# A change to a kernel

A Trainium2 kernel in Tile for eight cores. Each change is traced through the code before it is run; then its result is given, and at the end why.

## The inputs

From the reference program:

~~~python
D_MODEL = 1024
BATCH = 1
SEQ = 512
DEPTH = 2
N_MIXERS = 4
EXPAND = 2
D_INNER = EXPAND * D_MODEL
NORM_EPS = 1e-6
ROPE_THETA = 10000.0
Q_BLOCK = 128
A_HEADS = 16
A_HEAD_DIM = D_INNER // A_HEADS
A_IDX_HEADS = 16
A_IDX_DIM = 64
A_TOPK_MAX = 256
A_SPLITS = (A_HEADS * A_HEAD_DIM, A_HEAD_DIM, A_HEAD_DIM, A_IDX_HEADS * A_IDX_DIM, A_IDX_DIM, A_IDX_HEADS, D_INNER)
B_HEADS = 16
B_HEAD_DIM = D_INNER // B_HEADS
B_CONFIGS = ((128, 1), (512, 4), (2048, 16))
C_HEADS = 8
C_QK_DIM = D_MODEL // C_HEADS
C_V_DIM = D_INNER // C_HEADS
C_CHUNK = 128
C_SPLITS = (C_HEADS * C_QK_DIM, C_HEADS * C_QK_DIM, D_INNER, D_INNER)
D_HEADS = 16
D_K_DIM = D_INNER // D_HEADS
D_V_DIM = D_INNER // D_HEADS
D_CHUNK = 64
kernel_name = "hybrid_dsa_dilated_retnet_hgrn2_trunk"
_drawn_inputs = setup_float32
def setup_float32(seed: int = 0) -> dict:
    key = jax.random.key(0)
    ks = jax.random.split(key, 13)
    a_cols = sum(A_SPLITS)
    c_cols = sum(C_SPLITS)
    na, nb_, nc, nd = (_n_layers_of(m) for m in range(N_MIXERS))
    def w(k, shape, fan_in):
        return jax.random.normal(k, shape, jnp.float32) * (fan_in ** -0.5)
    return {
        "x": jax.random.normal(ks[0], (BATCH, SEQ, D_MODEL), jnp.float32),
        "norm_g": 1.0 + 0.02 * jax.random.normal(ks[1], (DEPTH, D_MODEL), jnp.float32),
        "final_g": 1.0 + 0.02 * jax.random.normal(ks[2], (D_MODEL,), jnp.float32),
        "a_w_in": w(ks[3], (na, D_MODEL, a_cols), D_MODEL),
        "a_w_out": w(ks[4], (na, D_INNER, D_MODEL), D_INNER),
        "b_w_in": w(ks[5], (nb_, D_MODEL, 4 * D_INNER), D_MODEL),
        "b_w_out": w(ks[6], (nb_, D_INNER, D_MODEL), D_INNER),
        "c_w_in": w(ks[7], (nc, D_MODEL, c_cols), D_MODEL),
        "c_w_out": w(ks[8], (nc, D_INNER, D_MODEL), D_INNER),
        "d_w_in": w(ks[9], (nd, D_MODEL, 4 * D_INNER), D_MODEL),
        "d_w_out": w(ks[10], (nd, D_INNER, D_MODEL), D_INNER),
        "hgrn_lb_logits": 0.5 * jax.random.normal(ks[11], (DEPTH, D_INNER), jnp.float32),
    }
def setup_float32(seed=0):
    import zlib
    import numpy as np
    out = dict(_drawn_inputs(seed))
    spreads = {}
    factors = {'norm_g': 4.63, 'final_g': 2.786}
    for name, (base, spread) in spreads.items():
        noise = np.random.default_rng([zlib.crc32(name.encode()), seed]).standard_normal(out[name].shape)
        drawn = base * np.exp(spread * noise) if base else spread * noise
        out[name] = __import__('jax').numpy.asarray(drawn.astype(out[name].dtype))
    for name, factor in factors.items():
        out[name] = (out[name] * factor).astype(out[name].dtype)
    return out
def setup_inputs():
    return {k: jnp.asarray(v).astype(jnp.bfloat16) for k, v in setup_float32(0).items()}
~~~

## The kernel

This version passes the check below.

~~~python
import numpy as np
import ml_dtypes
import concourse.bass as bass
from concourse import mybir
F32 = mybir.dt.float32
F16 = mybir.dt.float16
BF = mybir.dt.bfloat16
ALU = mybir.AluOpType
ACT = mybir.ActivationFunctionType
AX = mybir.AxisListType
G = [list(range(8))]
ET = mybir.EngineType
ENG = {ET.PE, ET.Activation, ET.DVE, ET.Pool}
NR = 5
WS = 1024.0
def input_shard_spec():
    return {}
def _tables():
    f = (10000.0 ** (-np.arange(0, 128, 2) / 128.0)).astype(np.float32)
    t = np.arange(512).astype(np.float32)
    ang = (t[:, None] * f[None, :]).astype(np.float32)
    c = np.cos(ang.astype(np.float64)).astype(np.float32)
    s = np.sin(ang.astype(np.float64)).astype(np.float32)
    ci, si = c[:, ::2] / WS, s[:, ::2] / WS
    own = np.zeros((8, 64, 244), np.float32)
    qrot = np.zeros((8, 128, 2, 64), np.float32)
    cm = np.zeros((8, 64, 512), np.float32)
    i = np.arange(64)
    kap = np.arange(512)
    tk = 8 * (16 * (kap // 128) + kap % 16) + (kap % 128) // 16
    for r in range(8):
        tt = 8 * i + r
        own[r, :, 0:64] = c[tt]
        own[r, :, 64:128] = s[tt]
        own[r, :, 128:160] = ci[tt]
        own[r, :, 160:192] = si[tt]
        own[r, :, 192:200] = np.arange(1, 9)
        own[r, :, 208:211] = [384.5, 384.5, 257.5]
        for a in range(NR):
            w = 4.0 ** -(a + 1)
            own[r, :, 211 + 3 * a:214 + 3 * a] = np.arange(1, 4) * (w / 4 - w)
            own[r, :, 226 + 3 * a:229 + 3 * a] = w
        own[r, :, 241:244] = np.array([0.25, 0.5, 0.75]) - 2.0 ** -13 / 3
        own[r, :, 200] = np.where(tt < 128, -1e29, 1e38)
        qrot[r, 0:64, 0] = c[tt].T
        qrot[r, 64:128, 0] = c[tt].T
        qrot[r, 0:64, 1] = s[tt].T
        qrot[r, 64:128, 1] = -s[tt].T
        cm[r] = np.where(tk[None, :] <= tt[:, None], 0.0, -1e30)
    tn = (8 * i[None, :] + np.arange(8)[:, None]).reshape(-1)
    iqrot = np.zeros((128, 2, 512), np.float32)
    for p in range(128):
        j = p % 32
        iqrot[p, 0] = ci[tn, j]
        iqrot[p, 1] = si[tn, j] if p < 64 else -si[tn, j]
    rot1 = np.zeros((128, 2, 512), np.float16)
    for p in range(128):
        rot1[p, 0] = c[tk, p % 64]
        rot1[p, 1] = s[tk, p % 64]
    b1 = np.zeros((128, 2, 512), np.float16)
    tau = tk[:128]
    for blk in range(4):
        d = 128 * (3 - blk) + tau[:, None] - tau[None, :]
        m = (d >= 0) * ((d <= 128).astype(int) + (d % 4 == 0) + (d % 16 == 0))
        v = np.where(m > 0, np.log(np.maximum(m, 1)), -60000.0)
        b1[:, 0, blk * 128:(blk + 1) * 128] = v
        b1[:, 1, (3 - blk) * 128:(4 - blk) * 128] = v.T
    misc = np.zeros((128, 776), np.float32)
    for b in range(4):
        for r in range(8):
            for il in range(16):
                p = r * 16 + il
                misc[16 * b + il, b * 128 + p] = 1.0
                misc[p, 512 + b * 64 + 16 * b + il] = 1.0
                misc[p, 768 + r] = 1.0
    bf = ml_dtypes.bfloat16
    return dict(own=own, qrot=qrot, cm=cm.astype(bf), iqrot=iqrot, rot1=rot1, b1=b1, misc=misc.astype(bf), ident=np.eye(128).astype(bf))
def kernel(tc, ins, outs):
    nc = tc.nc
    V, S, P, T, Q = nc.vector, nc.scalar, nc.gpsimd, nc.tensor, nc.sync
    tb = {k: nc.inline_tensor(v, name="tb_" + k) for k, v in _tables().items()}
    x = ins["x"][0]
    aw = ins["a_w_in"][0].rearrange("(k p) c -> p k c", p=128)
    awo = ins["a_w_out"][0].rearrange("(h p) c -> p h c", p=128)
    bw = ins["b_w_in"][0].rearrange("(k p) (g c) -> p k g c", p=128, g=4)
    bwo = ins["b_w_out"][0].rearrange("(h p) c -> p h c", p=128)
    out = outs[0][0]
    with tc.sbuf_pool(name="sb", bufs=1) as sb, tc.sbuf_pool(name="wk", bufs=2) as wk, \
            tc.psum_pool(name="ps", bufs=6) as ps, tc.psum_pool(name="pacc", bufs=2) as pacc:
        def bank(shape=(128, 512), dt=F32, name="p"):
            return ps.tile(list(shape), dt, tag="p", name=name)
        def abank(shape=(128, 512), dt=F32, name="o"):
            return pacc.tile(list(shape), dt, tag="o", name=name)
        share = {"fa0": "xT", "fa1": "xh", "wikf": "sz1x", "wqk": "xin", "q1": "wq", "q2": "wz", "sz1": "zz", "sqj": "zz", "hgd0": "iqrot", "hgd1": "th",
                 "sz": "xT", "Sm": "iqa", "below": "iqb", "r1": "iqd", "rz": "iqr", "od0": "wiqh", "od1": "wiql", "fo": "xo",
                 "cs": "qd", "vT1": "qst", "v1": "zd", "htok": "wq", "h2": "zz", "qh10": "kall", "pTa": "xin1", "pTb": "wkv",
                 "m0": "wik", "m1": "wikh", "m2": "wikl", "e00": "xoh", "e01": "iqh", "e10": "iql", "e11": "vall",
                 "qh00": "Wh", "qh01": "Wl", "qh11": "kc", "dg10": "Sn", "dg11": "junk", "oz10": "mb", "oz11": "cm",
                 "self_": "wiq", "selb": "wiqp", "qsw": "iqr", "iqp": "wiqh", "qr": "wiql", "oz": "wiq", "b1": "zst"}
        def st(shape, dt, name):
            return sb.tile(list(shape), dt, name=name, tag=share.get(name, name))
        def gate(tile_ap, dep_ap):
            P.tensor_copy(tile_ap, dep_ap)
        idb = st([128, 128], BF, "idb")
        gl = st([16, 128], BF, "gl")
        xo = st([64, 1024], BF, "xo")
        own = st([64, 244], F32, "own")
        xin = st([128, 4, 1024], BF, "xin")
        wkv = st([128, 8, 256], BF, "wkv")
        wik = st([128, 8, 80], BF, "wik")
        wiq = st([128, 8, 128], BF, "wiq")
        iqrot = st([128, 2, 512], F32, "iqrot")
        qrot = st([128, 2, 64], F32, "qrot")
        misc = st([128, 776], BF, "misc")
        cm = st([64, 512], BF, "cm")
        wq = st([128, 8, 256], BF, "wq")
        wz = st([128, 8, 256], BF, "wz")
        xr = x.rearrange("(a p) d -> p a d", p=128)
        Q.dma_start(out=idb[:], in_=tb["ident"][:, :])
        Q.dma_start(out=xin[:, :, 0:512], in_=xr[:, :, 0:512])
        Q.dma_start(out=gl[:], in_=ins["norm_g"][:, :].rearrange("l (k p) -> (l k) p", p=128))
        pid = Q.partition_id()
        Q.dma_start(out=wiq[:], in_=aw[:, :, bass.ds(pid * 128 + 2304, 128)])
        Q.dma_start(out=xo[:], in_=x.rearrange("(i c) d -> c i d", c=8)[bass.ds(pid, 1), :, :].rearrange("c i d -> (c i) d"))
        Q.dma_start(out=wik[:], in_=aw[:, :, 3328:3408])
        Q.dma_start(out=xin[:, :, 512:1024], in_=xr[:, :, 512:1024])
        Q.dma_start(out=wkv[:], in_=aw[:, :, 2048:2304])
        Q.dma_start(out=own[:], in_=tb["own"][bass.ds(pid, 1), :, :].rearrange("c i d -> (c i) d"))
        Q.dma_start(out=iqrot[:], in_=tb["iqrot"][:, :, :])
        Q.dma_start(out=wq[:], in_=aw[:, :, bass.ds(pid * 256, 256)])
        Q.dma_start(out=misc[:], in_=tb["misc"][:, :])
        Q.dma_start(out=wz[:], in_=aw[:, :, bass.ds(pid * 256 + 3408, 256)])
        Q.dma_start(out=cm[:], in_=tb["cm"][bass.ds(pid, 1), :, :].rearrange("c i d -> (c i) d"))
        Q.dma_start(out=qrot[:], in_=tb["qrot"][bass.ds(pid, 1), :, :, :].rearrange("c p a i -> (c p) a i"))
        id16 = st([128, 128], F16, "id16")
        idf = st([64, 64], F32, "idf")
        onesb = st([128, 128], BF, "onesb")
        ones16 = st([128, 128], F16, "ones16")
        onesf = st([128, 128], F32, "onesf")
        mhalf = st([128, 1], F32, "mhalf")
        wrm = st([128, 512], F16, "wrm")
        def warm(n):
            pw = bank()
            for _ in range(n):
                T.matmul(pw[:], ones16[:], wrm[:], start=True, stop=True)
        sq = st([64, 1024], F32, "sqj")
        ssq = st([64, 1], F32, "ssq")
        ms = st([64, 1], F32, "ms")
        rst = st([64, 1], F32, "rst")
        xoT = st([128, 8, 64], F16, "xoT")
        xoh = st([128, 8, 64], F16, "xoh")
        xT = st([128, 8, 8, 64], F16, "xT")
        xh = st([128, 8, 8, 64], F16, "xh")
        gf = st([128, 2, 8], F32, "gf")
        gs = st([128, 8], F32, "gs")
        wiqh = st([128, 8, 128], F16, "wiqh")
        wiql = st([128, 8, 128], F16, "wiql")
        wiqp = st([128, 8, 128], BF, "wiqp")
        wikf = st([128, 8, 80], F32, "wikf")
        wikh = st([128, 8, 80], F16, "wikh")
        wikl = st([128, 8, 80], F16, "wikl")
        with tc.manual_schedule(engines=ENG):
            P.memset(ones16[:], 1.0)
            P.memset(wrm[:], 0.0)
            P.memset(mhalf[:], -0.5)
            P.tensor_copy(id16[:], idb[:])
            P.tensor_copy(idf[:], idb[0:64, 0:64])
            P.memset(onesf[:], 1.0)
            warm(6)
            def xpose(k):
                px = bank([128, 512], BF)
                for a in range(4):
                    T.transpose(px[:, a * 128:(a + 1) * 128], xin[:, a, k * 128:(k + 1) * 128], idb[:])
                S.copy(xT[:, k, :, :], px[:].rearrange("p (i c) -> p c i", c=8))
            for k in range(4):
                xpose(k)
            pg = bank([128, 16], BF)
            T.transpose(pg[:], gl[:], idb[0:16, 0:16])
            V.tensor_copy(gf[:].rearrange("p l k -> p (l k)"), pg[:])
            V.tensor_scalar(gs[:], gf[:, 0, :], WS, None, ALU.mult)
            for t in range(2):
                P.tensor_copy(wiqp[:].rearrange("p k (t h j) -> p k t h j", t=2, h=2)[:, :, t, :, :], wiq[:].rearrange("p k (h t j) -> p k t h j", h=2, t=2)[:, :, t, :, :])
            P.tensor_tensor(wikf[:], wik[:], gs[:].unsqueeze(2).to_broadcast([128, 8, 80]), ALU.mult)
            P.tensor_copy(wikh[:], wikf[:])
            P.tensor_tensor(wikl[:], wikf[:], wikh[:], ALU.subtract)
            pxo = bank([128, 8, 64], BF)
            for k in range(8):
                T.transpose(pxo[:, k, :], xo[:, k * 128:(k + 1) * 128], idb[0:64, 0:64])
            warm(9)
            S.copy(xoT[:], pxo[:])
            S.activation(sq[:], xo[:], ACT.Square, accum_out=ssq[:])
            for k in range(8):
                V.tensor_scalar(wiqh[:, k, :], wiqp[:, k, :], gs[:, k:k + 1], None, ALU.mult)
                V.scalar_tensor_tensor(wiql[:, k, :], wiqp[:, k, :], gs[:, k:k + 1], wiqh[:, k, :], ALU.mult, ALU.subtract)
            V.tensor_scalar(ms[:], ssq[:], 1.0 / 1024, 1e-6, ALU.mult, ALU.add)
            P.tensor_tensor(rst[:], ms[:], mhalf[0:64, :], ALU.pow)
            V.tensor_tensor(xoh[:], xoT[:], gf[:, 0, :].unsqueeze(2).to_broadcast([128, 8, 64]), ALU.mult)
            piq = abank()
            def iqmm(k):
                for j, w_ in enumerate((wiqh, wiql)):
                    T.matmul(piq[:], w_[:, k, :], xT[:, k, :, :], start=(k == 0 and j == 0), stop=(k == 7 and j == 1))
            for k in range(4, 8):
                xpose(k)
            for k in range(4):
                iqmm(k)
            pk2 = bank([64, 80])
            n = 0
            for k in range(8):
                for w_ in (wikh, wikl):
                    T.matmul(pk2[:], xoT[:, k, :], w_[:, k, :], start=(n == 0), stop=(n == 15))
                    n += 1
            pk = bank([64, 256])
            for k in range(8):
                T.matmul(pk[:], xoh[:, k, :], wkv[:, k, :], start=(k == 0), stop=(k == 7))
            for k in range(4, 8):
                iqmm(k)
            iwr = st([64, 16], F32, "iwr")
            S.mul(iwr[:], pk2[:, 64:80], 1.0 / WS)
            ro = st([64, 192], F32, "ro")
            V.tensor_scalar(ro[:], own[:, 0:192], rst[:], None, ALU.mult)
            dg = st([64, 64], F32, "dg")
            V.tensor_scalar(dg[:], idf[:], rst[:], None, ALU.mult)
            P.memset(onesb[:], 1.0)
            for k in range(6, 8):
                P.tensor_scalar(xh[:, k, :, :], xT[:, k, :, :], gf[:, 0, k:k + 1], None, ALU.mult)
            self_ = st([64, 4, 128], F32, "self_")
            P.tensor_copy(self_[:], misc[0:64, 0:512].rearrange("p (b q) -> p b q", b=4))
            def rope_tok(dst, src, cos, sin, d, nm):
                ta = st([64, 2 * d], F32, nm + "a")
                tb_ = st([64, 2 * d], F32, nm + "b")
                cb = cos.unsqueeze(1).to_broadcast([64, 2, d])
                V.tensor_tensor(ta[:].rearrange("p (t j) -> p t j", t=2), src.rearrange("p (t j) -> p t j", t=2), cb, ALU.mult)
                V.tensor_tensor(tb_[:, 0:d], src[:, d:2 * d], sin, ALU.mult)
                V.tensor_tensor(tb_[:, d:2 * d], src[:, 0:d], sin, ALU.mult)
                V.tensor_tensor(dst[:, 0:d], ta[:, 0:d], tb_[:, 0:d], ALU.subtract)
                V.tensor_tensor(dst[:, d:2 * d], ta[:, d:2 * d], tb_[:, d:2 * d], ALU.add)
            ikr = st([64, 64], F32, "ikr")
            rope_tok(ikr, pk2[:, 0:64], ro[:, 128:160], ro[:, 160:192], 32, "ri")
            kst = st([64, 3, 128], F16, "kst")
            V.memset(kst[:, 2, 64:128], 0.0)
            rope_tok(kst[:, 0, :], pk[:, 0:128], ro[:, 0:64], ro[:, 64:128], 64, "rk")
            V.tensor_copy(kst[:, 1, 0:64], ikr[:])
            V.tensor_copy(kst[:, 1, 64:128], ikr[:])
            V.tensor_tensor(kst[:, 2, 0:64], ikr[:], kst[:, 1, 0:64], ALU.subtract)
            vst = st([64, 128], F16, "vst")
            V.tensor_scalar(vst[:], pk[:, 128:256], rst[:], 0.5, ALU.mult, ALU.mult)
            for k in range(3):
                S.activation(xh[:, k, :, :], xT[:, k, :, :], ACT.Copy, scale=gf[:, 0, k:k + 1])
            pkt = bank([128, 3, 64], F16)
            for a in range(3):
                T.transpose(pkt[:, a, :], kst[:, a, :], id16[0:64, 0:64])
            kT = st([128, 3, 64], F16, "kT")
            S.copy(kT[:], pkt[:])
            prr = bank([128, 64])
            T.matmul(prr[:], onesf[0:64, :], dg[:], start=True, stop=True)
            piw = bank([128, 4, 16])
            for b in range(4):
                T.matmul(piw[:, b, :], self_[:, b, :], iwr[:], start=True, stop=True)
            rrow = st([128, 64], F32, "rrow")
            for k in range(3, 6):
                S.activation(xh[:, k, :, :], xT[:, k, :, :], ACT.Copy, scale=gf[:, 0, k:k + 1])
            ta = st([128, 512], F32, "iqa")
            tb2 = st([128, 512], F32, "iqb")
            iqr = st([128, 512], F32, "iqr")
            iqh = st([128, 8, 64], F16, "iqh")
            iql = st([128, 8, 64], F16, "iql")
            V.tensor_tensor(ta[:], piq[:], iqrot[:, 0, :], ALU.mult)
            V.tensor_tensor(tb2[0:64, :], piq[64:128, :], iqrot[64:128, 1, :], ALU.mult)
            V.tensor_tensor(tb2[64:128, :], piq[0:64, :], iqrot[0:64, 1, :], ALU.mult)
            V.tensor_tensor(iqr[:], ta[:], tb2[:], ALU.add)
            S.copy(iqh[:].rearrange("p c i -> p (c i)"), iqr[:])
            S.copy(rrow[:], prr[:])
            V.tensor_tensor(iql[:].rearrange("p c i -> p (c i)"), iqr[:], iqh[:].rearrange("p c i -> p (c i)"), ALU.subtract)
            iwm = st([128, 4, 2, 8], F32, "iwm")
            V.tensor_tensor(iwm[:], piw[:].rearrange("p b (r g) -> p b g r", g=2),
                            misc[:, 768:776].unsqueeze(1).unsqueeze(1).to_broadcast([128, 4, 2, 8]), ALU.mult)
            iwp = st([128, 4, 2], F32, "iwp")
            V.tensor_reduce(iwp[:], iwm[:], AX.X, ALU.add)
            iwh = st([128, 4, 2], F16, "iwh")
            V.tensor_copy(iwh[:], iwp[:])
            iwl = st([128, 4, 2], F16, "iwl")
            V.tensor_tensor(iwl[:], iwp[:], iwh[:], ALU.subtract)
            Wh = st([128, 8, 2, 64], F16, "Wh")
            Wl = st([128, 8, 2, 64], F16, "Wl")
            sTb = misc[:, 512:768].rearrange("p (b i) -> p b i", b=4).unsqueeze(2).to_broadcast([128, 4, 2, 64])
            P.memset(Wh[:, :, 1, :], 0.0)
            P.memset(Wl[:, :, 1, :], 0.0)
            V.tensor_tensor(Wh[:, :, 0, :].rearrange("p (b g) i -> p b g i", b=4), sTb, iwh[:].unsqueeze(3).to_broadcast([128, 4, 2, 64]), ALU.mult)
            V.tensor_tensor(Wl[:, :, 0, :].rearrange("p (b g) i -> p b g i", b=4), sTb, iwl[:].unsqueeze(3).to_broadcast([128, 4, 2, 64]), ALU.mult)
            qrs = st([128, 2, 64], F32, "qrs")
            V.scalar_tensor_tensor(qrs[:], qrot[:], 128.0 ** -0.5, rrow[:].unsqueeze(1).to_broadcast([128, 2, 64]), ALU.mult, ALU.mult)
        kall = st([128, 8, 3, 64], F16, "kall")
        vall = st([128, 4, 128], F16, "vall")
        iqd = st([128, 2, 8, 64], F16, "iqd")
        with tc.collective(replica_groups=G, shared_outs=[kall[:], vall[:]], sems=2, stream="e1a") as cc:
            n1 = cc.remote_dma_broadcast_einops(kall[:], kT[:], remote_sem=cc.sems[0], repeat="R p a i -> S p R a i")
            n2 = cc.remote_dma_broadcast_einops(vall[:], vst[:], remote_sem=cc.sems[1], repeat="R (k i) f -> S (R i) k f", sizes=dict(k=4, i=16))
            cc.wait_inc(cc.sems[0], n1, acquire=[kall[:]])
            cc.wait_inc(cc.sems[1], n2, acquire=[vall[:]])
        with tc.collective(replica_groups=G, shared_outs=[iqd[:]], sems=1, stream="e1b") as cc:
            tot = 0
            for hl, src in ((0, iqh), (1, iql)):
                for t in range(2):
                    tot += cc.remote_dma_broadcast_einops(
                        iqd[hl * 64 + t * 32:hl * 64 + t * 32 + 32, :, :, :], src[t * 64:t * 64 + 64, :, :],
                        remote_sem=cc.sems[0], rearrange="R (h j) S i -> S j h R i", sizes=dict(h=2, j=32))
            cc.wait_inc(cc.sems[0], tot, acquire=[iqd[:]])
        qst = st([128, 2, 8, 64], F16, "qst")
        zst = st([128, 2, 8, 64], F16, "zst")
        qd = st([128, 8, 2, 64], F16, "qd")
        zd = st([128, 8, 2, 64], F16, "zd")
        def proj(w_, dst, h):
            pq = bank([128, 512])
            for k in range(8):
                T.matmul(pq[:], w_[:, k, h * 128:(h + 1) * 128], xh[:, k, :, :], start=(k == 0), stop=(k == 7))
            S.copy(dst[:, h, :, :].rearrange("p c i -> p (c i)"), pq[:])
        def a2a(dst, recv, nm):
            with tc.collective(replica_groups=G, shared_outs=[recv[:]], sems=1, stream=nm) as cc:
                n1 = cc.remote_dma_broadcast_einops(recv[:], dst[:], remote_sem=cc.sems[0], rearrange="R p h S i -> S p R h i")
                cc.wait_inc(cc.sems[0], n1, acquire=[recv[:]])
        REG2 = {ET.PE, ET.Activation, ET.DVE}
        with tc.manual_schedule(engines=REG2):
            proj(wq, qst, 0)
            proj(wq, qst, 1)
            proj(wz, zst, 0)
        a2a(qst, qd, "e2q")
        mb = st([128, 512], BF, "mb")
        P.memset(mb[64:128, :], 0.0)
        selb = st([128, 4, 2, 128], BF, "selb")
        for g in range(2):
            P.tensor_copy(selb[:, :, g, :], misc[:, 0:512].rearrange("p (b q) -> p b q", b=4))
        def kslot(tile, a, nb, lo=0, hi=128):
            return tile[lo:hi, :, a, :].rearrange("p r (k i) -> p k r i", k=4)[:, 0:nb, :, :]
        iqp = st([128, 2, 4, 8, 16], F16, "iqp")
        for g in range(2):
            V.tensor_copy(iqp[:, g, :, :, :], iqd[:, g, :, :].rearrange("p r (b i) -> p b r i", b=4))
        kc = st([128, 4, 128], F16, "kc")
        P.tensor_copy(kc[:].rearrange("p k (r i) -> p k r i", r=8), kslot(kall, 0, 4))
        pscf = abank([128, 512])
        psc = pscf[0:64, :]
        tiles = [(b, g) for b in (3, 2, 1, 0) for g in range(2)]
        rel = {}
        def score(b, g):
            N = 128 * (b + 1)
            pr = bank([128, 512])
            T.matmul(pr[:, 0:N], iqp[:, g, b, :, :], kslot(kall, 1, b + 1), start=True, stop=False)
            T.matmul(pr[:, 0:N], iqp[:, g, b, :, :], kslot(kall, 2, b + 1), start=False, stop=True)
            rh = wk.tile([128, 512], F16, tag="rh", name="rh", bufs=3)
            S.activation(rh[:, 0:N], pr[:, 0:N], ACT.Relu)
            rl = wk.tile([128, 512], F16, tag="rl", name="rl", bufs=3)
            V.scalar_tensor_tensor(rl[:, 0:N], pr[:, 0:N], 0.0, rh[:, 0:N], ALU.max, ALU.subtract)
            rel[(b, g)] = (rh, rl)
        def ssum(n, b, g):
            N = 128 * (b + 1)
            rh, rl = rel[(b, g)]
            T.matmul(pscf[:, 0:N], Wh[:, 2 * b + g, :, :], rh[:, 0:N], start=(n == 0), stop=False)
            T.matmul(pscf[:, 0:N], Wl[:, 2 * b + g, :, :], rh[:, 0:N], start=False, stop=False)
            T.matmul(pscf[:, 0:N], Wh[:, 2 * b + g, :, :], rl[:, 0:N], start=False, stop=(n == 7))
        with tc.manual_schedule(engines={ET.PE}):
            for n in range(10):
                if n < 8:
                    score(*tiles[n])
                if n >= 2:
                    ssum(n - 2, *tiles[n - 2])
            proj(wz, zst, 1)
            warm(46)
        a2a(zst, zd, "e2z")
        with tc.manual_schedule(engines={ET.Activation, ET.Pool, ET.PE, ET.SP}):
            qf = qd[:].rearrange("p r h i -> p (r h) i")
            qsw = st([128, 16, 64], F16, "qsw")
            S.copy(qsw[0:64, :, :], qf[64:128, :, :])
            S.copy(qsw[64:128, :, :], qf[0:64, :, :])
            q1 = st([128, 16, 64], F32, "q1")
            q2 = st([128, 16, 64], F32, "q2")
            qr = st([128, 4, 2, 8, 16], F16, "qr")
            P.tensor_tensor(q1[:], qf, qrs[:, 0, :].unsqueeze(1).to_broadcast([128, 16, 64]), ALU.mult)
            P.tensor_tensor(q2[:], qsw[:], qrs[:, 1, :].unsqueeze(1).to_broadcast([128, 16, 64]), ALU.mult)
            for g in range(2):
                P.tensor_tensor(qr[:, :, g, :, :], q1[:, g * 8:g * 8 + 8, :].rearrange("p r (b i) -> p b r i", b=4),
                                q2[:, g * 8:g * 8 + 8, :].rearrange("p r (b i) -> p b r i", b=4), ALU.subtract)
            wo0 = [sb.tile([128, 4, 1024], BF, name="wo0", tag="wo%d" % j) for j in range(4)]
            wl1 = st([128, 8, 4, 256], BF, "wl1")
            rot1 = st([128, 2, 512], F16, "rot1")
            b1 = st([128, 2, 512], F16, "b1")
            gF = st([64, 1024], BF, "gF")
            gate(wo0[0][0:1, 0, 0:1], zd[0:1, 0, 0, 0:1])
            for j in range(4):
                for e in range(2):
                    Q.dma_start(out=wo0[j][:, e * 2:e * 2 + 2, :], in_=awo[:, j * 4 + e * 2:j * 4 + e * 2 + 2, :])
            for k in range(0, 8, 2):
                for e in range(2):
                    Q.dma_start(out=wl1[:, k + e, :, :], in_=bw[:, k + e, :, bass.ds(pid * 256, 256)])
            Q.dma_start(out=rot1[:], in_=tb["rot1"][:, :, :])
            Q.dma_start(out=b1[:], in_=tb["b1"][:, :, :])
            Q.dma_start(out=gF[:], in_=ins["final_g"][:].unsqueeze(0).to_broadcast([64, 1024]))
            zz = st([128, 16, 64], F32, "zz")
            P.tensor_tensor(zz[:], zd[:].rearrange("p r h i -> p (r h) i"), rrow[:].unsqueeze(1).to_broadcast([128, 16, 64]), ALU.mult)
            th = st([128, 16, 64], F32, "th")
            S.activation(th[:], zz[:], ACT.Tanh, scale=0.5)
            sz = st([128, 16, 64], F32, "sz")
            P.tensor_tensor(sz[:], zz[:], th[:], ALU.mult)
            P.tensor_tensor(sz[:], sz[:], zz[:], ALU.add)
            wqk = st([128, 8, 2, 2, 128], BF, "wqk")
            for g in range(2):
                for t in range(2):
                    P.tensor_copy(wqk[:, :, g, t, :].rearrange("p k (h j) -> p k h j", h=2), wl1[:, :, g, :].rearrange("p k (h t j) -> p k t h j", h=2, t=2)[:, :, t, :, :])
            lo = st([64, 1], F32, "lo")
            V.tensor_reduce(lo[:], psc, AX.X, ALU.min)
            Sm = st([64, 512], F32, "Sm")
            V.scalar_tensor_tensor(Sm[:], psc, lo[:], cm[:], ALU.subtract, ALU.add)
            hi = st([64, 1], F32, "hi")
            V.tensor_reduce(hi[:], Sm[:], AX.X, ALU.max)
            V.tensor_scalar(hi[:], hi[:], 1e-30, None, ALU.max)
            inv = st([64, 1], F32, "inv")
            V.reciprocal(inv[:], hi[:])
            Sn = st([64, 512], F16, "Sn")
            V.tensor_scalar(Sn[:], Sm[:], inv[:], -1.0, ALU.mult, ALU.max)
            cnt = st([64, NR + 1, 3], F32, "cnt")
            lev = st([64, NR], F32, "lev")
            thrs = st([64, NR + 1, 3], F32, "thrs")
            td = st([64, NR, 3], F32, "td")
            j3 = st([64, 3], F32, "j3")
            junk = st([64, 512], F16, "junk")
            junk2 = st([64, 512], F16, "junk2")
            for r in range(NR):
                t_ = own[:, 241:244] if r == 0 else thrs[:, r, :]
                S.activation(junk2[:], Sn[:], ACT.Sign, bias=t_[:, 2:3], scale=-1.0, accum_out=cnt[:, r, 2:3])
                V.tensor_scalar(junk[:], Sn[:], t_[:, 0:1], 0.0, ALU.is_lt, ALU.add, accum_out=cnt[:, r, 0:1])
                V.tensor_scalar(junk[:], Sn[:], t_[:, 1:2], 0.0, ALU.is_lt, ALU.add, accum_out=cnt[:, r, 1:2])
                V.tensor_tensor(td[:, r, :], t_, own[:, 211 + 3 * r:214 + 3 * r], ALU.add)
                V.scalar_tensor_tensor(j3[:], cnt[:, r, :], 1.0, own[:, 208:211], ALU.mult, ALU.is_le, accum_out=lev[:, r:r + 1])
                V.scalar_tensor_tensor(thrs[:, r + 1, :], own[:, 226 + 3 * r:229 + 3 * r], lev[:, r:r + 1], td[:, r, :], ALU.mult, ALU.add)
            up = st([64, 1], F32, "up")
            V.tensor_scalar(up[:], thrs[:, NR, 0:1], 3.0 * 4.0 ** -(NR + 1), None, ALU.add)
            V.tensor_scalar(junk[:], Sn[:], up[:], 0.0, ALU.is_ge, ALU.add, accum_out=cnt[:, NR, 0:1])
            below = st([64, 512], F32, "below")
            V.scalar_tensor_tensor(below[:], Sn[:], up[:], Sm[:], ALU.is_lt, ALU.mult)
            rk = st([64, 1], F32, "rk")
            V.tensor_scalar(rk[:], cnt[:, NR, 0:1], -1.0, 128.0, ALU.mult, ALU.add)
            V.tensor_scalar(rk[:], rk[:], 8.0, None, ALU.min)
            m8 = st([64, 8], F32, "m8")
            V.max(m8[:], below[:])
            thr = st([64, 1], F32, "thr")
            j8 = st([64, 8], F32, "j8")
            V.scalar_tensor_tensor(j8[:], own[:, 192:200], rk[:], m8[:], ALU.is_equal, ALU.mult, accum_out=thr[:])
            V.tensor_scalar(thr[:], thr[:], own[:, 200:201], -1e29, ALU.min, ALU.max)
            V.tensor_scalar(mb[0:64, :], Sm[:], thr[:], -1e30, ALU.is_lt, ALU.mult)
            oz = st([128, 16, 64], F16, "oz")
            dgs, pes = {}, {}
            def rows0(b):
                N = 128 * (b + 1)
                dgm = wk.tile([128, 2, 128], BF, tag="dgm", name="dgm", bufs=3)
                for g in range(2):
                    pS = bank([128, 512])
                    T.matmul(pS[:, 0:N], qr[:, b, g, :, :], kc[:, 0:b + 1, :], start=True, stop=False)
                    T.matmul(pS[:, 0:N], selb[:, b, g, :], mb[:, 0:N], start=False, stop=True)
                    mx = wk.tile([128, 1], F32, tag="mx", name="mx", bufs=4)
                    V.tensor_reduce(mx[:], pS[:, 0:N], AX.X, ALU.max, negate=True)
                    V.tensor_scalar(dgm[:, g, :], idb[:], mx[:], None, ALU.mult)
                dgs[b] = dgm
            def cols0(b):
                pe = wk.tile([128, 4, 256], F16, tag="pe", name="pe", bufs=3)
                for k0 in range(0, b + 1, 2):
                    nk = min(2, b + 1 - k0)
                    pt = bank([128, 2, 256])
                    for k in range(k0, k0 + nk):
                        o_ = pt[:, k - k0, :]
                        T.matmul(o_, kc[:, k, :], qr[:, b, :, :, :], start=True, stop=False)
                        T.matmul(o_, mb[:, k * 128:(k + 1) * 128], selb[:, b, :, :], start=False, stop=False)
                        T.matmul(o_, onesb[:], dgs[b][:], start=False, stop=True)
                    S.activation(pe[:, k0:k0 + nk, :], pt[:, 0:nk, :], ACT.Exp)
                pes[b] = pe
            po0, dgrs = {}, {}
            def pv0(b):
                if b % 2:
                    po0[b // 2] = abank([128, 2, 256])
                po = po0[b // 2][:, b % 2, :]
                pc = bank([128, 2])
                for g in range(2):
                    for k in range(b + 1):
                        T.matmul(pc[:, g:g + 1], pes[b][:, k, g * 128:(g + 1) * 128], ones16[:, 0:1], start=(k == 0), stop=(k == b))
                for k in range(b + 1):
                    T.matmul(po, vall[:, k, :], pes[b][:, k, :], start=(k == 0), stop=(k == b))
                rd = wk.tile([128, 2], F32, tag="rd", name="rd", bufs=4)
                V.reciprocal(rd[:], pc[:])
                dgr = wk.tile([128, 2, 128], F16, tag="dgr", name="dgr", bufs=4)
                V.tensor_tensor(dgr[:], id16[:].unsqueeze(1).to_broadcast([128, 2, 128]), rd[:].unsqueeze(2).to_broadcast([128, 2, 128]), ALU.mult)
                dgrs[b] = dgr
            def fin0(b):
                pb = bank([128, 256])
                T.matmul(pb[:], ones16[:], dgrs[b][:], start=True, stop=True)
                sr = wk.tile([128, 256], F32, tag="sr", name="sr", bufs=2)
                V.tensor_tensor(sr[:].rearrange("p (h i) -> p h i", i=16), pb[:].rearrange("p (h i) -> p h i", i=16), sz[:, :, 16 * b:16 * b + 16], ALU.mult)
                V.tensor_tensor(oz[:, :, 16 * b:16 * b + 16], po0[b // 2][:, b % 2, :].rearrange("p (h i) -> p h i", i=16), sr[:].rearrange("p (h i) -> p h i", i=16), ALU.mult)
            rows0(3)
            rows0(2)
            warm(2)
            cols0(3)
            rows0(1)
            rows0(0)
            cols0(2)
            pv0(3)
            cols0(1)
            fin0(3)
            pv0(2)
            cols0(0)
            pv0(1)
            fin0(2)
            pv0(0)
            warm(4)
            fin0(1)
            fin0(0)
            warm(4)
        hT = st([128, 8, 64], F32, "hT")
        hg = [st([128, 4, 64], F16, "hg%d" % a) for a in range(2)]
        hs = st([128, 8, 64], BF, "hs")
        hgd = [st([128, 8, 4, 64], F16, "hgd%d" % a) for a in range(2)]
        for a in range(2):
            py = bank([128, 4, 64])
            for k in range(4):
                d = a * 4 + k
                for h in range(16):
                    T.matmul(py[:, k, :], wo0[h // 4][:, h % 4, d * 128:(d + 1) * 128], oz[:, h, :], start=(h == 0), stop=(h == 15))
            V.tensor_tensor(hT[:, a * 4:a * 4 + 4, :], py[:], xoT[:, a * 4:a * 4 + 4, :], ALU.add)
            V.tensor_tensor(hg[a][:], hT[:, a * 4:a * 4 + 4, :], gf[:, 1, a * 4:a * 4 + 4].unsqueeze(2).to_broadcast([128, 4, 64]), ALU.mult)
            S.activation(hs[:, a * 4:a * 4 + 4, :], hT[:, a * 4:a * 4 + 4, :], ACT.Square)
            with tc.collective(replica_groups=G, shared_outs=[hgd[a][:]], sems=1, stream="e3%d" % a) as cc:
                n1 = cc.remote_dma_broadcast_einops(hgd[a][:], hg[a][:], remote_sem=cc.sems[0], repeat="R p k i -> S p R k i")
                cc.wait_inc(cc.sems[0], n1, acquire=[hgd[a][:]])
        def rstd_row(sqt, nm):
            pss = bank([64, 1])
            for k in range(8):
                T.matmul(pss[:], sqt[:, k, :], onesb[:, 0:1], start=(k == 0), stop=(k == 7))
            m_ = st([64, 1], F32, nm + "m")
            V.tensor_scalar(m_[:], pss[:], 1.0 / 1024, 1e-6, ALU.mult, ALU.add)
            r_ = st([64, 1], F32, nm + "r")
            P.tensor_tensor(r_[:], m_[:], mhalf[0:64, :], ALU.pow)
            d_ = st([64, 64], F32, nm + "d")
            V.tensor_scalar(d_[:], idf[:], r_[:], None, ALU.mult)
            warm(4)
            pr_ = bank([128, 64])
            T.matmul(pr_[:], onesf[0:64, :], d_[:], start=True, stop=True)
            rr = st([128, 64], F32, nm + "rr")
            V.tensor_copy(rr[:], pr_[:])
            return rr
        r1o = rstd_row(hs, "n1")
        warm(6)
        r1 = st([128, 8, 64], F32, "r1")
        with tc.collective(replica_groups=G, shared_outs=[r1[:]], sems=1, stream="e3r") as cc:
            n1 = cc.remote_dma_broadcast_einops(r1[:], r1o[:], remote_sem=cc.sems[0], repeat="R p i -> S p R i")
            cc.wait_inc(cc.sems[0], n1, acquire=[r1[:]])
        wo1 = [sb.tile([128, 4, 1024], BF, name="wo1", tag="wo%d" % j) for j in range(4)]
        with tc.manual_schedule(engines={ET.SP}):
          gate(wo1[0][0:1, 0, 0:1], r1[0:1, 0, 0:1])
          for j in range(4):
            for e in range(2):
                Q.dma_start(out=wo1[j][:, e * 2:e * 2 + 2, :], in_=bwo[:, j * 4 + e * 2:j * 4 + e * 2 + 2, :])
        def hm(k):
            return hgd[k // 4][:, :, k % 4, :].rearrange("p r (k i) -> p k r i", k=4)
        r1k = r1[:].rearrange("p r (k i) -> p k r i", k=4)
        cs = st([128, 2, 512], F16, "cs")
        for a in range(2):
            V.tensor_tensor(cs[:, a, :].rearrange("p (k r i) -> p k r i", k=4, r=8), rot1[:, a, :].rearrange("p (k r i) -> p k r i", k=4, r=8), r1k, ALU.mult)
        rz = st([128, 512], F32, "rz")
        P.tensor_copy(rz[:].rearrange("p (k r i) -> p k r i", k=4, r=8), r1k)
        qkh = []
        pqk = [[bank() for t in range(2)] for g in range(2)]
        for a in range(2):
            for g in range(2):
                for t in range(2):
                    for k in range(4 * a, 4 * a + 4):
                        T.matmul(pqk[g][t][:], wqk[:, k, g, t, :], hm(k), start=(k == 0), stop=(k == 7))
        for g in range(2):
            ab = []
            for t in range(2):
                e = st([128, 512], F16, "e%d%d" % (g, t))
                S.activation(e[:], pqk[g][t][:], ACT.Copy, scale=(128.0 ** -0.5 if g == 0 else 1.0))
                ab.append(e)
            m = [st([128, 512], F16, "m%d" % j) for j in range(4)]
            V.tensor_tensor(m[0][:], ab[0][:], cs[:, 0, :], ALU.mult)
            V.tensor_tensor(m[1][:], ab[1][:], cs[:, 1, :], ALU.mult)
            V.tensor_tensor(m[2][:], ab[0][:], cs[:, 1, :], ALU.mult)
            V.tensor_tensor(m[3][:], ab[1][:], cs[:, 0, :], ALU.mult)
            hh = []
            for h in range(2):
                l, r = 64 * h, 64 * h + 64
                o_ = st([128, 512], F16, "qh%d%d" % (g, h))
                V.tensor_tensor(o_[0:64, :], m[0][l:r, :], m[1][l:r, :], ALU.subtract)
                V.tensor_tensor(o_[64:128, :], m[2][l:r, :], m[3][l:r, :], ALU.add)
                hh.append(o_)
            qkh.append(hh)
        rz16 = st([128, 512], F16, "rz16")
        P.tensor_copy(rz16[:], rz[:])
        c16 = st([128, 1], F16, "c16")
        P.memset(c16[:], 0.5 / 128)
        prt = bank([128, 4])
        for k in range(4):
            T.matmul(prt[:, k:k + 1], rz16[:, k * 128:(k + 1) * 128], c16[:], start=True, stop=True)
        rt = st([128, 4], F32, "rt")
        S.copy(rt[:], prt[:])
        v1 = st([128, 4, 256], F16, "v1")
        vT1 = st([128, 2, 512], F16, "vT1")
        for h in range(2):
            pv = abank([128, 512])
            for k in range(8):
                T.matmul(pv[:], wl1[:, k, 2, h * 128:(h + 1) * 128], hm(k), start=(k == 0), stop=(k == 7))
            S.copy(vT1[:, h, :], pv[:])
        for k2 in range(4):
            pv = bank([128, 256], F16)
            for h in range(2):
                T.transpose(pv[:, h * 128:(h + 1) * 128], vT1[:, h, k2 * 128:(k2 + 1) * 128], id16[:])
            S.activation(v1[:, k2, :], pv[:], ACT.Copy, scale=rt[:, k2:k2 + 1])
        (qh, kh) = qkh
        dg1 = [st([128, 4, 128], BF, "dg1%d" % h) for h in range(2)]
        oz1 = [st([128, 8, 64], F16, "oz1%d" % h) for h in range(2)]
        od = [st([128, 8, 64], F16, "od%d" % h) for h in range(2)]
        sz1 = st([128, 2, 512], F32, "sz1")
        pT1 = [st([128, 4, 512], F16, "pT" + "ab"[h]) for h in range(2)]
        def rows1(h):
            for b in range(4):
                N = 128 * (b + 1)
                pS = bank([128, 512])
                T.matmul(pS[:, 0:N], qh[h][:, b * 128:(b + 1) * 128], kh[h][:, 0:N], start=True, stop=True)
                mx = wk.tile([128, 1], F32, tag="mx", name="mx", bufs=4)
                jk = wk.tile([128, 512], BF, tag="jk", name="jk", bufs=2)
                V.tensor_tensor_reduce(jk[:, 0:N], pS[:, 0:N], b1[:, 0, (3 - b) * 128:512], 1.0, -3e38, ALU.add, ALU.max, mx[:])
                V.tensor_scalar(dg1[h][:, b, :], idb[:], mx[:], -1.0, ALU.mult, ALU.mult)
        def zproj(h):
            pz = bank([128, 512])
            for k in range(8):
                T.matmul(pz[:], wl1[:, k, 3, h * 128:(h + 1) * 128], hm(k), start=(k == 0), stop=(k == 7))
            z1 = wk.tile([128, 512], F32, tag="z1", name="z1")
            V.tensor_tensor(z1[:], pz[:], rz[:], ALU.mult)
            t1 = wk.tile([128, 512], F32, tag="t1", name="t1")
            S.activation(t1[:], z1[:], ACT.Tanh, scale=0.5)
            P.tensor_tensor(t1[:], t1[:], z1[:], ALU.mult)
            P.tensor_tensor(sz1[:, h, :], t1[:], z1[:], ALU.add)
        def cols1(h):
            for k in range(4):
                w = 512 - 128 * k
                pt = bank([128, 512])
                T.matmul(pt[:, 0:w], kh[h][:, k * 128:(k + 1) * 128], qh[h][:, k * 128:512], start=True, stop=False)
                T.matmul(pt[:, 0:w], id16[:], b1[:, 1, 0:w], start=False, stop=False)
                T.matmul(pt[:, 0:w], onesb[:], dg1[h][:, k:4, :], start=False, stop=True)
                S.activation(pT1[h][:, k, k * 128:512], pt[:, 0:w], ACT.Exp)
        def pv1(h):
            pD = abank()
            pO = abank()
            pc = bank([128, 4])
            for b in range(4):
                for k in range(b + 1):
                    T.matmul(pc[:, b:b + 1], pT1[h][:, k, b * 128:(b + 1) * 128], ones16[:, 0:1], start=(k == 0), stop=(k == b))
            for k in range(4):
                T.matmul(pO[:, k * 128:512], v1[:, k, h * 128:(h + 1) * 128], pT1[h][:, k, k * 128:512], start=(k == 0), stop=(k == 3))
            rd = wk.tile([128, 4], F32, tag="rd1", name="rd1")
            V.reciprocal(rd[:], pc[:])
            dgr = wk.tile([128, 4, 128], F16, tag="dgr1", name="dgr1")
            V.tensor_tensor(dgr[:], id16[:].unsqueeze(1).to_broadcast([128, 4, 128]), rd[:].unsqueeze(2).to_broadcast([128, 4, 128]), ALU.mult)
            T.matmul(pD[:], ones16[:], dgr[:], start=True, stop=True)
            sr = wk.tile([128, 512], F32, tag="z1", name="sr1")
            V.tensor_tensor(sr[:], pD[:], sz1[:, h, :], ALU.mult)
            V.tensor_tensor(oz1[h][:].rearrange("p c (k i) -> p k c i", k=4), pO[:].rearrange("p (k c i) -> p k c i", k=4, c=8),
                            sr[:].rearrange("p (k c i) -> p k c i", k=4, c=8), ALU.mult)
            with tc.collective(replica_groups=G, shared_outs=[od[h][:]], sems=1, stream="e4%d" % h) as cc:
                n1 = cc.remote_dma_broadcast_einops(od[h][:], oz1[h][:], remote_sem=cc.sems[0], rearrange="R p S i -> S p R i")
                cc.wait_inc(cc.sems[0], n1, acquire=[od[h][:]])
        rows1(0)
        zproj(0)
        rows1(1)
        cols1(0)
        zproj(1)
        pv1(0)
        cols1(1)
        pv1(1)
        idF = st([128, 128], F32, "idF")
        P.tensor_copy(idF[:], idb[:])
        ss2 = st([64, 2], F32, "ss2")
        fo = st([64, 1024], BF, "fo")
        for a in range(2):
            py = bank([128, 4, 64])
            for k in range(4):
                d = a * 4 + k
                for r in range(8):
                    T.matmul(py[:, k, :], wo1[r // 2][:, 2 * (r % 2), d * 128:(d + 1) * 128], od[0][:, r, :], start=(r == 0), stop=(r == 7))
            V.tensor_tensor(hT[:, a * 4:a * 4 + 4, :], py[:], hT[:, a * 4:a * 4 + 4, :], ALU.add)
        sqj2 = st([64, 512], F32, "sqj2")
        pths = []
        for a in range(2):
            py = bank([128, 4, 64])
            for k in range(4):
                d = a * 4 + k
                for r in range(8):
                    T.matmul(py[:, k, :], wo1[r // 2][:, 2 * (r % 2) + 1, d * 128:(d + 1) * 128], od[1][:, r, :], start=(r == 0), stop=(r == 7))
            V.tensor_tensor(hT[:, a * 4:a * 4 + 4, :], py[:], hT[:, a * 4:a * 4 + 4, :], ALU.add)
        for a in range(2):
            pth = abank([64, 512])
            for k in range(4):
                T.transpose(pth[:, k * 128:(k + 1) * 128], hT[:, a * 4 + k, :], idF[:])
            S.activation(sqj2[:], pth[:], ACT.Square, accum_out=ss2[:, a:a + 1])
            pths.append(pth)
        mf = st([64, 1], F32, "mf")
        V.tensor_tensor(mf[:], ss2[:, 0:1], ss2[:, 1:2], ALU.add)
        V.tensor_scalar(mf[:], mf[:], 1.0 / 1024, 1e-6, ALU.mult, ALU.add)
        r2 = st([64, 1], F32, "r2")
        P.tensor_tensor(r2[:], mf[:], mhalf[0:64, :], ALU.pow)
        fa = [st([64, 8, 512], BF, "fa%d" % a) for a in range(2)]
        for a in range(2):
            sl = slice(a * 512, (a + 1) * 512)
            V.scalar_tensor_tensor(fo[:, sl], pths[a][:], r2[:], gF[:, sl], ALU.mult, ALU.mult)
            with tc.collective(replica_groups=G, shared_outs=[fa[a][:]], sems=1, stream="e5%d" % a) as cc:
                n1 = cc.remote_dma_broadcast_einops(fa[a][:], fo[:, sl], remote_sem=cc.sems[0], repeat="R p d -> S p R d")
                cc.wait_inc(cc.sems[0], n1, acquire=[fa[a][:]])
        for a in range(2):
            Q.dma_start(out=out.rearrange("(i c) d -> i c d", c=8)[:, :, a * 512:(a + 1) * 512], in_=fa[a][:])
~~~

## The check

Each version is built for the chip and then run in the instruction-level simulator with its race detector on. The run must end, and the outputs must be finite and agree with the reference within bounds. A version can fail by a data race, a semaphore race, a deadlock, NaN or inf, wrong values, a read of memory that it has not written, or a refusal by the build. The simulator fills memory that was never written with NaN and refuses most reads of bytes that still belong to an earlier tile. Tile gives a tile its slot at its first write; tiles of one tag take their slots in the order in which the code first writes them, while other ready work may be reordered; a deadlock over slots is found when the kernel is built. The race detector takes semaphore waits and drains, with what follows from them, as order. Queue order serves between TensorE's matmuls and transposes, except in the row-tile case below; on another engine it does not order a compute instruction's write after an earlier compute instruction's read, whatever the distance. It also counts as data races, when nothing orders them, two engines on one PSUM bank and 32-partition quadrant, reads included; two matmuls from different row tiles of one tiling mode into one bank and quadrant; and two Pool instructions in which different Q7 cores both read or both write the same 16 partitions, the cores being counted from each operand's start partition. A wait on an engine's compute instruction covers its earlier compute instructions. Most reads of SBUF or PSUM bytes last written under another tensor's name are refused, padding included.

## Change 1, to the kernel above

~~~diff
--- before.py
+++ after.py
@@ -92,7 +92,7 @@
         def abank(shape=(128, 512), dt=F32, name="o"):
             return pacc.tile(list(shape), dt, tag="o", name=name)
         share = {"fa0": "xT", "fa1": "xh", "wikf": "sz1x", "wqk": "xin", "q1": "wq", "q2": "wz", "sz1": "zz", "sqj": "zz", "hgd0": "iqrot", "hgd1": "th",
-                 "sz": "xT", "Sm": "iqa", "below": "iqb", "r1": "iqd", "rz": "iqr", "od0": "wiqh", "od1": "wiql", "fo": "xo",
+                 "sz": "xT", "Sc": "ta9", "Sm": "iqa", "below": "iqb", "r1": "iqd", "rz": "iqr", "od0": "wiqh", "od1": "wiql", "fo": "xo",
                  "cs": "qd", "vT1": "qst", "v1": "zd", "htok": "wq", "h2": "zz", "qh10": "kall", "pTa": "xin1", "pTb": "wkv",
                  "m0": "wik", "m1": "wikh", "m2": "wikl", "e00": "xoh", "e01": "iqh", "e10": "iql", "e11": "vall",
                  "qh00": "Wh", "qh01": "Wl", "qh11": "kc", "dg10": "Sn", "dg11": "junk", "oz10": "mb", "oz11": "cm",
@@ -395,26 +395,22 @@
             Q.dma_start(out=gF[:], in_=ins["final_g"][:].unsqueeze(0).to_broadcast([64, 1024]))
             zz = st([128, 16, 64], F32, "zz")
             P.tensor_tensor(zz[:], zd[:].rearrange("p r h i -> p (r h) i"), rrow[:].unsqueeze(1).to_broadcast([128, 16, 64]), ALU.mult)
-            th = st([128, 16, 64], F32, "th")
-            S.activation(th[:], zz[:], ACT.Tanh, scale=0.5)
-            sz = st([128, 16, 64], F32, "sz")
-            P.tensor_tensor(sz[:], zz[:], th[:], ALU.mult)
-            P.tensor_tensor(sz[:], sz[:], zz[:], ALU.add)
             wqk = st([128, 8, 2, 2, 128], BF, "wqk")
             for g in range(2):
                 for t in range(2):
                     P.tensor_copy(wqk[:, :, g, t, :].rearrange("p k (h j) -> p k h j", h=2), wl1[:, :, g, :].rearrange("p k (h t j) -> p k t h j", h=2, t=2)[:, :, t, :, :])
-            lo = st([64, 1], F32, "lo")
-            V.tensor_reduce(lo[:], psc, AX.X, ALU.min)
+            nlo = st([64, 1], F32, "nlo")
+            V.tensor_reduce(nlo[:], psc, AX.X, ALU.min, negate=True)
+            Sc = st([64, 512], F32, "Sc")
+            hi = st([64, 1], F32, "hi")
+            V.tensor_tensor_reduce(Sc[:], psc, cm[:], 1.0, -3e38, ALU.add, ALU.max, hi[:])
             Sm = st([64, 512], F32, "Sm")
-            V.scalar_tensor_tensor(Sm[:], psc, lo[:], cm[:], ALU.subtract, ALU.add)
-            hi = st([64, 1], F32, "hi")
-            V.tensor_reduce(hi[:], Sm[:], AX.X, ALU.max)
-            V.tensor_scalar(hi[:], hi[:], 1e-30, None, ALU.max)
+            S.activation(Sm[:], Sc[:], ACT.Identity, bias=nlo[:])
+            V.tensor_scalar(hi[:], hi[:], nlo[:], 1e-30, ALU.add, ALU.max)
             inv = st([64, 1], F32, "inv")
             V.reciprocal(inv[:], hi[:])
             Sn = st([64, 512], F16, "Sn")
-            V.tensor_scalar(Sn[:], Sm[:], inv[:], -1.0, ALU.mult, ALU.max)
+            V.tensor_scalar(Sn[:], Sc[:], nlo[:], inv[:], ALU.add, ALU.mult)
             cnt = st([64, NR + 1, 3], F32, "cnt")
             lev = st([64, NR], F32, "lev")
             thrs = st([64, NR + 1, 3], F32, "thrs")
@@ -432,19 +428,24 @@
                 V.scalar_tensor_tensor(thrs[:, r + 1, :], own[:, 226 + 3 * r:229 + 3 * r], lev[:, r:r + 1], td[:, r, :], ALU.mult, ALU.add)
             up = st([64, 1], F32, "up")
             V.tensor_scalar(up[:], thrs[:, NR, 0:1], 3.0 * 4.0 ** -(NR + 1), None, ALU.add)
-            V.tensor_scalar(junk[:], Sn[:], up[:], 0.0, ALU.is_ge, ALU.add, accum_out=cnt[:, NR, 0:1])
+            S.activation(junk2[:], Sn[:], ACT.Sign, bias=up[:], scale=-1.0, accum_out=cnt[:, NR, 0:1])
             below = st([64, 512], F32, "below")
             V.scalar_tensor_tensor(below[:], Sn[:], up[:], Sm[:], ALU.is_lt, ALU.mult)
-            rk = st([64, 1], F32, "rk")
-            V.tensor_scalar(rk[:], cnt[:, NR, 0:1], -1.0, 128.0, ALU.mult, ALU.add)
-            V.tensor_scalar(rk[:], rk[:], 8.0, None, ALU.min)
             m8 = st([64, 8], F32, "m8")
             V.max(m8[:], below[:])
+            rk = st([64, 1], F32, "rk")
+            V.tensor_scalar(rk[:], cnt[:, NR, 0:1], 0.5, -128.0, ALU.mult, ALU.add)
+            V.tensor_scalar(rk[:], rk[:], 8.0, None, ALU.min)
             thr = st([64, 1], F32, "thr")
             j8 = st([64, 8], F32, "j8")
             V.scalar_tensor_tensor(j8[:], own[:, 192:200], rk[:], m8[:], ALU.is_equal, ALU.mult, accum_out=thr[:])
             V.tensor_scalar(thr[:], thr[:], own[:, 200:201], -1e29, ALU.min, ALU.max)
             V.tensor_scalar(mb[0:64, :], Sm[:], thr[:], -1e30, ALU.is_lt, ALU.mult)
+            th = st([128, 16, 64], F32, "th")
+            S.activation(th[:], zz[:], ACT.Tanh, scale=0.5)
+            sz = st([128, 16, 64], F32, "sz")
+            P.tensor_tensor(sz[:], zz[:], th[:], ALU.mult)
+            P.tensor_tensor(sz[:], sz[:], zz[:], ALU.add)
             oz = st([128, 16, 64], F16, "oz")
             dgs, pes = {}, {}
             def rows0(b):
~~~

### Trace

1. The hunks in order.
 - `share` gains `"Sc": "ta9"`, a tag that no other tile has.
 - `th`, `sz` (ScalarE Tanh, two Pool ops) move from before the `wqk` copies to after `mb`.
 - `lo` becomes `nlo` with `negate=True`.
 - `Sc` [64,512] F32 and `hi` come from one `tensor_tensor_reduce` on `psc` and `cm`.
 - `Sm` is written by ScalarE, as Identity with bias `nlo`.
 - `hi` gets `+ nlo` and the floor 1e-30 in one op.
 - `Sn` becomes `(Sc + nlo) * inv`; the second operation `max` with -1.0 is gone.
 - The last count becomes a ScalarE Sign into `junk2` and `cnt[:, NR, 0:1]`; `rk` uses 0.5 and -128; `m8` moves ahead of `rk`.

2. Tag `ta9`: does the extra 2048 bytes fit?
 - Large tags: `wo0`-`wo3` 32768 and `wl1` 16384; `xin`, `xT`, `xh` 24576; seven of 4096 (`wkv`, `iqrot`, `wq`, `wz`, `zz`, `th`, `xin1`) 28672; `kall` 3072; `sz1x` 2560; nineteen of 2048 make 38912; sixteen units of 1024 make 16384. Sum 163328.
 - Middle sizes (weights of 1280, `misc`, `own`, identities, rope, `kst` and so on) about 15296 padded, scalars padded to 32 bytes about 1120.
 - Pool `wk`: 3072+3072+1536+6144+2048+2048+2048+4096+4096+2048+320 = 30528.
 - Before: about 210272. After: about 212320. The Trainium skill gives about 208 KiB usable. It fits with about 500 bytes left, if nothing else is reserved; a thin margin, but the sum does not exceed the limit.

3. `V.tensor_reduce(nlo[:], psc, AX.X, ALU.min, negate=True)`: is the input or the output negated? `rows0` uses max with `negate=True` and `cols0` adds the result through `onesb` as minus the row maximum, which needs the output negated. So `nlo` = -min(psc).

4. `V.tensor_tensor_reduce(Sc[:], psc, cm[:], 1.0, -3e38, ALU.add, ALU.max, hi[:])`: legality and value. It has one PSUM input and one SBUF input at partition 0, and the argument order is that of `rows1`. Allowed keys give psc, masked keys give about -1e30. Each row has its own token allowed, so `hi` is the largest allowed psc, and then `hi + nlo` equals the old maximum of `Sm`. `hi` and `Sc` are written here before any read of them.

5. `S.activation(Sm[:], Sc[:], ACT.Identity, bias=nlo[:])`: bias is a [64,1] F32 pointer and scale is 1, so allowed entries are psc - min and masked ones remain near -1e30. The Trainium skill lists identity among the 1-ULP functions. `below` and `mb` both read this same `Sm`, so a rounding difference would be seen alike by threshold and mask. Tag `iqa` was last `ta`, long since read. Tile supplies the cross-engine waits.

6. `V.tensor_scalar(Sn[:], Sc[:], nlo[:], inv[:], ALU.add, ALU.mult)`: two pointer scalars, both F32, so the operands are legal. Range:
 - Allowed entry: (psc - min)/hi, in 0 to 1, fine in F16.
 - Masked entry: about -1e30 * inv. The F16 limit is 65504. It would fit only if `hi` exceeded about 1.5e25, whereas the scores are of ordinary size.
 - Every row except token 511 has masked keys: core 0, i = 0 is token 0, with 511 of 512 masked.
 - Should a row's `hi` meet its 1e-30 floor, even the F32 product is -1e60.
 The old line ended `-1.0, ALU.max`, which turned those entries into -1. Now they convert to -inf in F16 on every core, unless the conversion saturates; the Trainium skill does not say that it does.

7. Does -inf become a wrong value downstream?
 - Sign: scale -1 gives +inf, plus a finite bias is +inf, sign +1, the right count.
 - `is_lt` gives 1, also right.
 - `below`: `(Sn < up) * Sm` multiplies 1 by -1e30, not by `Sn`, so there is no NaN.
 - `Sn` has no other reader before its slot passes to `dg10`.
 So the infinity stays inside `Sn`, and the ranks come out as before. The remaining matter is that an infinite intermediate is itself a failure where the check takes NaN or inf on the way.

8. New count: sum of sign(up - Sn) is lt - gt. Without ties that is 512 - 2*ge, so `rk` = 256 - ge - 128 = 128 - ge, as before. Ties: `up` is a multiple of 2^-12 less 2^-13/3, rounded to F32, which no F16 value equals. For r = 0..4 the existing bounds 384.5 and 257.5 are untouched: 512 - 2*128 = 256 passes and 258 does not. The bytes of `cnt[:, NR, 0:1]` are written by ScalarE before `rk` reads them; columns 1 and 2 of that row stay unread.

9. `junk2` gets a sixth ScalarE writer, and `cnt` now has a further ScalarE write in another row. The earlier `junk2` writes are on the same engine and nobody reads them. `m8` before `rk` alters no dependency: `j8` still needs both.

10. Moved `th`, `sz`: is there a cycle? ScalarE order is now the `qsw` copies, `Sm`, five Signs, the last Sign, Tanh, then Exp. VectorE feeds the Signs without needing `th`. Pool does `zz`, four `wqk` copies waiting on the `wl1` DMAs, then `sz`. Those DMAs follow the `gate` on `zd`, earlier on Pool. `fin0` reads `sz` later and `cols0` needs only `mb` and the `rows0` maxima. Nothing earlier waits for `th`. Slots: `sz` follows `xT` and precedes `fa0`; `th` precedes `hgd1`; `zz` precedes `sz1`. The order of first writes in each tag is kept.

11. Weighing. No race or cycle appears: the reordered engines have acyclic dependencies, and the new cross-engine reads go through tiles that Tile tracks. Selection values are equivalent. Space is close but adds up under the limit. The one hard change of data is step 6: masked scores overflow to -inf in F16 on every core at the `Sn` write, since the clamp is lost. It is certain as arithmetic; what is less certain is whether an infinity that never reaches an output is counted. With inf on the way named as a failure, the forecast is that it is met at `Sn`; otherwise the version would run correctly.

Verdict before the run: it produces NaN or inf (chance of passing: 36 in 100).

### Result

The version produced NaN or inf.

~~~text
concourse.bass_interp.WorkerFailure: Worker process crashed during simulation: 1 (exit code 1), 2 (exit code 1), 3 (exit code 1), 4 (exit code 1), 5 (exit code 1), 6 (exit code 1), 7 (exit code 1), 8 (exit code 1)
Worker 1 raised bass_rust.NonfiniteError: Sn_670 has 16576 nonfinite elements, 50.5859375%
(The other workers' errors are in this exception's `raised`, and on stderr.)
~~~

## Trying a fix

Step 6 found it: `Sn` lost its clamp. Worker 1's 16576 of 32768 elements (50.5859375%) are exactly core 0's masked keys, 64*511 - 8*2016. A finite floor needs a third operation; `Sm` already holds the sum, so `mult`, `max` on it suffice.

~~~diff
--- before.py
+++ after.py
@@ -411,5 +411,5 @@
             V.reciprocal(inv[:], hi[:])
             Sn = st([64, 512], F16, "Sn")
-            V.tensor_scalar(Sn[:], Sc[:], nlo[:], inv[:], ALU.add, ALU.mult)
+            V.tensor_scalar(Sn[:], Sm[:], inv[:], -1.0, ALU.mult, ALU.max)
             cnt = st([64, NR + 1, 3], F32, "cnt")
             lev = st([64, NR], F32, "lev")
~~~

Masked entries become -1.0 before the F16 write, and allowed ones stay between 0 and 1, so `Sn` is finite. The Signs still count a masked key as below. `Sn` now waits for `Sm` on ScalarE, which precedes the Signs and needs only `Sc` and `nlo`, so no cycle arises. No space is added. The remaining risk is a fault behind the stop, in the new last count or the moved `th` and `sz`; both recount correctly. Chance of passing: 88 in 100.

The patched version passed the check.

The pass confirms the cure: the clamp stands before the F16 write again, and the new `hi`, the last Sign count and the moved `th` and `sz` ran without a fault, though none was run alone and the patched version was not run on a chip. Given up is the direct read of `Sc`: `Sn` now waits for ScalarE's `Sm`. The rest of the change stays, and no other printed line needs the same mending.

## Why change 1 failed

F16 holds magnitudes up to 65504, and the check refuses a tile with an infinity in it that later lines compare, even if they do nothing else with it. The first rule is a property of the format, and about -1e30 times `inv` is far past it; the second is shown by the message. Before the change, `ALU.max` with -1.0 bounded every masked entry in the same instruction, ahead of the conversion to F16.

In the code -inf is only compared and passed to Sign, and `below` multiplies by `Sm`, so the selection should be unchanged; that was not run. For a chip, the failing run shows only the checker's refusal.

The trace in hindsight. The forecast was right, for the real cause. Step 6 decided it. Step 10 leaves out that `cols0` also reads `kc`, `qr`, `selb` and `onesb`, all written earlier. Step 2's total of 212320 leaves about 500 bytes, and the build accepted the space; step 8's 512 - 2*ge and 128 - ge hold.

The failing run settles step 6's doubt whether the F16 conversion saturates (in the simulator it does not) and step 7's doubt whether an infinity that reaches no output is counted (it is). The patched version's pass bears out step 3's output negation, inferred from `rows0`, step 8's count and step 10's order. Step 7's path of -inf through the later lines stays untested, since the patched version never forms one.

To carry over. When a rewrite drops a clamp between a large masking constant and a write to F16, multiply the constant through and compare it with 65504. An infinity in an intermediate tile fails this check where later lines compare it, even if they do nothing else with it.
